# Two-layer transformer trunk with two attention kinds and Strassen-like feed-forward layers

A Trainium2 kernel in Tile, and a series of changes to it. Each change is traced through the code, then its result is given.

The kernel runs a forgetting-attention block and a latent-attention block, each followed by a squared-ReLU feed-forward layer, and ends with a normalisation. The fp32 operands of the projections are split into a high and a low float32r part, and `three` multiplies them in three matmuls into PSUM banks. Inside `ffn` the functions handed to `at` are sorted by step and rank and then called, and `Engine.call` adds a NoSync edge from each instruction on `tensor`, `vector` and `scalar`, and on `sync` in the steps below 9, to the one written before it on its engine. The residual `x` of layer 0 is parked in the DRAM tile `xmid` and read back by `reload`; layer 1 turns `x` into the token tiles `xtok`. Semaphores and slots come from Tile, with most working tiles in tag `r` of pool `rp` and raw weights in the two slots of tag `raw` or, for `quad`, the eight of tag `q`.

## The inputs

The reference program's inputs, by name, type and shape:

~~~text
x: float32 [1, 512, 1024]
norm_mix_g: float32 [2, 1024]
norm_ffn_g: float32 [2, 1024]
fox_w_in: float32 [1, 1024, 3088]
fox_b_f: float32 [1, 16]
fox_w_out: float32 [1, 1024, 1024]
kv_norm_g: float32 [1024]
mla_w_kv_a: float32 [1024, 320]
mla_kv_a_norm_g: float32 [256]
mla_w_kv_b: float32 [256, 2048]
mla_w_q_a: float32 [1, 1024, 384]
mla_q_a_norm_g: float32 [1, 384]
mla_w_q_b: float32 [1, 384, 1536]
mla_w_out: float32 [1, 1024, 1024]
ffn_w_up: float32 [2, 1024, 4096]
ffn_w_down: float32 [2, 4096, 1024]
final_norm_g: float32 [1024]
~~~

## The kernel

This version passes the check below. Parts that the changes do not touch are left out, as marked.

~~~python
import math
from contextlib import ExitStack
import numpy as np
import concourse.bass as bass
import concourse.tile as tile
from concourse import mybir
from concourse._compat import with_exitstack
from concourse.masks import make_identity
F32 = mybir.dt.float32
F32R = mybir.dt.float32r
I32 = mybir.dt.int32
AF = mybir.ActivationFunctionType
ALU = mybir.AluOpType
P = 128
D = 1024
S = 512
NB = S // P
KD = D // P
FH = 16
FHD = 64
MH = 8
NOPE = 128
ROPE = 64
KVR = 256
QR = 384
DFF = 4096
EPS = 1e-6
QK_SCALES = (FHD**-0.5, 1.0)
SKEW = 3
# ... lines 30 to 33 left out
RSQRT_BITS = 0x5F3759DF
MASK = -3.0e38
HALF = 512
CHUNKS = 3
PRODUCTS = {
    "q1": ("A11", "B11"),
    "q5": ("S1", "T1"),
    "p6": ("S2", "T2"),
    "x3": ("S4", "B22"),
    "x2": ("A12", "B21"),
    "x4": ("A22", "T4"),
    "p7": ("S3", "T3"),
}
STRAIGHT = {"x2": (0, 0), "x3": (0, 1), "x4": (1, 0)}
PATTERN = "U U q1 U q5 U p6 U x3 U x2 U x4 U p7".split()
CLOSING_PATTERN = "U U q1 U U q5 U p6 U U x3 U x2 p7 x4".split()
BEGIN = (0, -1, -1, 0, 1, 2, 3, 4, 4, 5)
V4_BEFORE = (5, 6)
def gain_columns():
    names = [("mix0", 8), ("ffn0", 8), ("kv", 8), ("mix1", 8), ("ffn1", 8), ("kva", 2), ("qa", 3), ("bf", 1)]
    at, out = 0, {}
    for n, w in names:
        out[n] = (at, w)
        at += w
    return out, at
GCOL, NG = gain_columns()
def pieces():
    out = [("f", 128)]
    out += [("qk", 1024)] * 2 + [("v", 1024)] * 4
# ... lines 63 to 67 left out
    out += [("kvb_v", 1024), ("kvb_n", 1024)] + [("qb_r", 384), ("qb_n", 768)] * 2
    out += [("kvb_n", 1024), ("qb_r", 384), ("qb_n", 768), ("kvb_v", 1024), ("qb_r", 384), ("qb_n", 768)]
    out += [("mo", 1024)] * 8
    out += [("ffn1", 1024)] * 32
    return out
PIECES = pieces()
APART = [i for n in ("fo", "mo") for i in [j for j, p in enumerate(PIECES) if p[0] == n][3:5]]
OFFS = np.concatenate([[0], np.cumsum([P * w for _, w in PIECES])]).tolist()
DOWN = OFFS[-1]
@with_exitstack
def trunk(ctx: ExitStack, tc: tile.TileContext, xT, wts, gains, fing, rope, out):
    real = tc.nc
    order = {"on": False, "loads": False, "last": {}}
    class Engine:
        def __init__(self, name):
            self.name, self.engine = name, getattr(real, name)
        def __getattr__(self, op):
            fn = getattr(self.engine, op)
            def call(*args, **kw):
                ins = fn(*args, **kw)
                if order["on"] and (self.name != "sync" or order["loads"]):
                    before = order["last"].get(self.name)
                    if before is not None:
                        tc.add_manual_dep(
                            ins.ins,
                            before,
                            mybir.DependencyInfo(mybir.DependencyClass.NoSync, mybir.DependencyReason.DATA),
                            reason="as written",
                        )
                    order["last"][self.name] = ins.ins.name
                return ins
            return call
    class Core:
        tensor, vector, scalar, sync = (Engine(n) for n in ("tensor", "vector", "scalar", "sync"))
        gpsimd = real.gpsimd
    nc = Core()
    const = ctx.enter_context(tc.tile_pool(name="const", bufs=1))
    wpool = ctx.enter_context(tc.tile_pool(name="wpool", bufs=3))
    rp = ctx.enter_context(tc.tile_pool(name="rp", bufs=RP1))
    tp_ = ctx.enter_context(tc.tile_pool(name="tmp", bufs=8))
    small = ctx.enter_context(tc.tile_pool(name="small", bufs=4))
    keep = ctx.enter_context(tc.tile_pool(name="keep", bufs=1, space=bass.MemoryType.DRAM))
    uid = [0]
    psum = {}
    def stage(name, **tags):
        if psum:
            psum["stack"].close()
        psum["stack"] = ExitStack()
        psum["pool"] = psum["stack"].enter_context(
            tc.tile_pool(name=f"ps_{name}", bufs=1, space=bass.MemoryType.PSUM, reuse_waits="tile")
        )
        psum["tags"] = tags
    def nm(s):
        uid[0] += 1
        return f"{s}{uid[0]}"
    def bank(tag, shape=(P, S)):
        return psum["pool"].tile(list(shape), F32, tag=tag, name=nm(tag), bufs=psum["tags"][tag])
    def rt(shape=(P, S)):
        return rp.tile(list(shape), F32R, tag="r", name=nm("r"))
    def tt(shape=(P, S)):
        return tp_.tile(list(shape), F32, tag="t", name=nm("t"))
    def f32(ap):
        return ap.bitcast(F32)
    mm = nc.tensor.matmul
    stage("fox", acc=3, sc=2, tp=3)
    gsb = const.tile([P, NG], F32, name="gsb")
    nc.scalar.dma_start(gsb, gains)
    ident = const.tile([P, P], F32, name="ident")
    make_identity(real, ident)
    ones = const.tile([P, 1], F32, name="ones")
    nc.vector.memset(ones, 1.0)
    warm = const.tile([P, 1], F32, name="warm")
    nc.scalar.copy(warm, ones)
    maskz = const.tile([P, S], F32, name="maskz")
    nc.gpsimd.memset(maskz, 0.0)
    nc.gpsimd.affine_select(
        out=maskz[:, S - P :], in_=maskz[:, S - P :], pattern=[[-1, P]], compare_op=ALU.is_ge, fill=MASK, base=0, channel_multiplier=1
    )
    def g(name, k=0):
        c = GCOL[name][0] + k
        return gsb[:, c : c + 1]
    def split(src, hi=None, lo=None):
        hi = rt() if hi is None else hi
        lo = rt() if lo is None else lo
        nc.scalar.copy(hi, src)
        nc.vector.tensor_tensor(lo, src, f32(hi), op=ALU.subtract)
        return hi, lo
    state = {"next": 0, "ready": {}}
    def emit_piece(n):
        name, w = PIECES[n]
        raw = wpool.tile([P, 1024], F32, tag="raw", name=nm("raw"), bufs=2)
# ... lines 159 to 165 left out
        hi = wpool.tile([P, 1024], F32R, tag="whi", name=nm("whi"))
        lo = wpool.tile([P, 1024], F32R, tag="wlo", name=nm("wlo"))
# ... lines 168 to 178 left out
    AHEAD = 1
    def piece(expect):
        n = state["next"]
        assert PIECES[n][0] == expect, (PIECES[n], expect)
        state["next"] += 1
        for j in range(n, min(n + 1 + AHEAD, len(PIECES))):
            if j not in state["ready"]:
                emit_piece(j)
        return state["ready"].pop(n)
    def three(dst, whi, wlo, xhi, xlo, start, stop, flip=False):
        if flip:
            mm(dst, xhi, whi, start=start, stop=False)
            mm(dst, xhi, wlo, start=False, stop=False)
            mm(dst, xlo, whi, start=False, stop=stop)
        else:
            mm(dst, whi, xhi, start=start, stop=False)
            mm(dst, whi, xlo, start=False, stop=False)
            mm(dst, wlo, xhi, start=False, stop=stop)
    def blocks(w, nk=KD, at=0):
        if isinstance(w, list):
            return w
        return [tuple(t[:, at + k * P : at + (k + 1) * P] for t in w) for k in range(nk)]
    def linear(dst, w, xs, nk=KD, at=0):
        for k, b in enumerate(blocks(w, nk, at)):
            three(dst, *b, *xs[k], k == 0, k == nk - 1)
    def scaled(x, gname, k):
        hi, lo = rt(), rt()
        nc.scalar.activation(out=hi, in_=x, func=AF.Copy, scale=g(gname, k))
        nc.vector.scalar_tensor_tensor(out=lo, in0=x, scalar=g(gname, k), in1=f32(hi), op0=ALU.mult, op1=ALU.subtract)
        return hi, lo
    def square_sum(acc, x, first, sq=None):
        if first:
            nc.scalar.activation(out=acc, in_=x, func=AF.Square)
        else:
            sq = tt(x.shape) if sq is None else sq
            nc.scalar.activation(out=sq, in_=x, func=AF.Square)
            nc.vector.tensor_tensor(acc, acc, sq, op=ALU.add)
    def rstd_of(acc, dim, mult=1.0, tag="tp"):
        nb = acc.shape[-1] // P
        ss = bank(tag, (P, nb))
        for tb in range(nb):
            mm(ss[:, tb : tb + 1], acc[:, tb * P : (tb + 1) * P], ones, start=True, stop=True)
        return rsqrt_mean(ss, dim, mult)
    def rsqrt_mean(ss, dim, mult=1.0, alone=False):
        nb = ss.shape[-1]
        v, y, a = (small.tile([P, nb], F32, tag=f"rs{j}", name=nm("rs")) for j in range(3))
# ... lines 225 to 239 left out
    def along_tokens(r, tag="tp"):
        nb = r.shape[-1]
        rb = bank(tag, (P, nb * P))
        for tb in range(nb):
            mm(rb[:, tb * P : (tb + 1) * P], r[:, tb : tb + 1].to_broadcast([P, P]), ident, start=True, stop=True)
        return rb
    def rstd_tile(r, tag="tp"):
        rb = along_tokens(r, tag)
        t = small.tile([P, S], F32, tag="rstd", name=nm("rstd"), bufs=2)
        nc.scalar.copy(t, rb)
        return t
    class Filler:
        def __init__(self):
            self.gens = []
            self.done = set()
        def add(self, key, gen):
            self.gens.append((key, gen))
        def run(self, n):
            while n > 0 and self.gens:
                key, gen = self.gens[0]
                c = next(gen, None)
                if c is None:
                    self.gens.pop(0)
                    self.done.add(key)
                else:
                    n -= c
        def until(self, key):
            while key not in self.done:
                self.run(1)
    def linear_gen(dst, w, xs, part=2):
        for k, b in enumerate(blocks(w)):
            three(dst, *b, *xs[k], k == 0, k == KD - 1)
            if (k + 1) % part == 0 and k + 1 < KD:
                yield 3 * part
    def soft_step(scs, n, biases):
        m, rs, r = (small.tile([P, 2], F32, tag=f"sm{j}", name=nm("sm"), bufs=4) for j in range(3))
# ... lines 276 to 288 left out
    def turn_unit(L, i, pth, ptl):
        n = (i + 1) * P
        tp = bank("tp")
        for j in range(i + 1):
            nc.tensor.transpose(tp[:, j * P : (j + 1) * P], L[:, j * P : (j + 1) * P], ident)
        src = tp[:, :n].rearrange("p (j q) -> p j q", q=P)
        nc.scalar.copy(pth[:, i : 4 * i + 1 : 3, :], src)
        nc.vector.tensor_tensor(ptl[:, i : 4 * i + 1 : 3, :], src, f32(pth[:, i : 4 * i + 1 : 3, :]), op=ALU.subtract)
    def attention(pairs, apool, start, scores, values, fill, per_step, out_gen):
        bufs = {}
        def turn(st, e):
            p, i, Ls = st
            if (p, e) not in bufs:
                bufs[p, e] = [apool.tile([P, 13, P], F32R, tag=t, name=nm(t), bufs=3) for t in ("pth", "ptl")]
            turn_unit(Ls[e], i, *bufs[p, e])
# ... lines 304 to 327 left out
    def out_begin(name, tags, outs, ready, part):
        mine = [(bank(t), blocks(piece(name))) for t in tags]
        outs += mine
        for ks in ((0, 2), (2, 4), (4, 6), (6, 7)):
            for pp, w in mine:
                for k in range(*ks):
                    while ready() <= k:
                        yield 1000
                    three(pp, *w[k], *part(k), k == 0, False)
                yield 3 * (ks[1] - ks[0])
    ctxs = []
    with ExitStack() as fx:
        vpool = fx.enter_context(tc.tile_pool(name="fox_v", bufs=12))
        apool = fx.enter_context(tc.tile_pool(name="fox_a", bufs=2))
        dpool = fx.enter_context(tc.tile_pool(name="fox_d", bufs=1, space=bass.MemoryType.DRAM))
# ... lines 343 to 362 left out
        rstd = rstd_tile(r)
        def qk_parts(pp, scale):
            t = tt()
            nc.vector.scalar_tensor_tensor(out=t, in0=pp, scalar=scale, in1=rstd, op0=ALU.mult, op1=ALU.mult)
            return split(t)
        def proj(p):
            res = []
            for scale in QK_SCALES:
                pp = bank("acc")
                yield from linear_gen(pp, piece("qk"), h)
                res.append(qk_parts(pp, scale))
                qk[p] = res
                yield 6
        v2 = {}
        def value_parts(q, tb, src):
            vt = vpool.tile([P, 4, 2, FHD], F32R, tag="v", name=nm("v"))
            src = src.rearrange("p (h d) -> p h d", d=FHD)
            nc.scalar.activation(out=vt[:, :, 0, :], in_=src, func=AF.Copy, scale=r[:, tb : tb + 1])
            nc.vector.scalar_tensor_tensor(
                out=vt[:, :, 1, :], in0=src, scalar=r[:, tb : tb + 1], in1=f32(vt[:, :, 0, :]), op0=ALU.mult, op1=ALU.subtract
            )
            v2[q, tb] = vt
        def forget_sums():
# ... lines 386 to 402 left out
            csc = dpool.tile([FH, S], F32, name="csc")
# ... lines 404 to 434 left out
        def start(p):
            if p:
                fill.until(("qk", p))
            for q in (p, p + 1):
                if q < FH // 2 and q not in nbs:
                    nb = apool.tile([P, 2, S], F32, tag="nb", name=nm("nb"))
                    nc.sync.dma_start(nb, csc[2 * q : 2 * q + 2, :].partition_broadcast(P))
                    nbs[q] = nb
# ... lines 443 to 455 left out
        def values(p, e, pth, ptl):
            if p >= 4:
                fill.until(("v4", 2 + (p - 4) // 2))
            if e == 0:
                ctxs.append(rt())
            cs = f32(ctxs[p])
            hd = 2 * p + e
            cx = bank("tp")
            for j in range(NB):
                w = v2[hd // 4, j][:, hd % 4].rearrange("p a d -> p (a d)")
                mm(cx[:, j * P :], w, pth[:, 4 * j : 3 * j + 4, :], start=j == 0, stop=False)
                mm(cx[:, j * P :], w, ptl[:, 4 * j : 3 * j + 4, :], start=False, stop=j == NB - 1)
            own = slice(e * FHD, (e + 1) * FHD)
            oth = slice((1 - e) * FHD, (2 - e) * FHD)
            nc.scalar.copy(cs[own], cx[oth])
            nc.vector.tensor_tensor(cs[own], cs[own], cx[own], op=ALU.add)
            whole[0] += e
        whole = [0]
        parts = {}
        def split_ctx(p):
            parts[p] = split(f32(ctxs[p]))
# ... lines 477 to 483 left out
        def ctx_part(k):
            if k not in parts:
                split_ctx(k)
            return parts[k]
        def out_gen(tags):
            return out_begin("fo", tags, outs, lambda: whole[0], ctx_part)
        fill.add("out", out_gen(["acc"] * 3))
        fill.run(12)
# ... lines 492 to 494 left out
    def out_proj(name, ctxs, res, outs):
        acc = tt()
        for f in range(KD):
            xf = f32(rt())
            nc.sync.dma_start(xf, res[:, f, :])
            if f < len(outs):
                op, w = outs[f]
                three(op, *w[KD - 1], *ctxs[KD - 1], False, True)
            else:
                op = bank("acc")
                linear(op, piece(name), ctxs)
            nc.vector.tensor_tensor(xf, xf, op, op=ALU.add)
            square_sum(acc, xf, f == 0)
            x.append(xf)
        return acc
    x = []
    acc = out_proj("fo", [parts[k] for k in range(KD)], xT, outs)
    def ffn(acc, layer, tokens, tail, begin):
        gname = f"ffn{layer}"
        base = DOWN + layer * (2 * CHUNKS) * HALF * D
        first = [n for n, _ in PIECES].index(gname)
        assert state["next"] == first, (state["next"], first)
        with ExitStack() as fs:
            rawp = fs.enter_context(tc.tile_pool(name="mlp_raw", bufs=8, reuse_waits="tile"))
            sp = fs.enter_context(tc.tile_pool(name="mlp_s", bufs=4, reuse_waits="tile"))
            h = [scaled(x[k], gname, k) for k in range(KD)]
            s, quads, s1, held, filled = {}, {}, {}, {}, set()
            norm = {}
            seq = [("U", n) for n in range(8)]
            for c in range(CHUNKS):
                n = 8 * (c + 1)
                for what in CLOSING_PATTERN if c == CHUNKS - 1 else PATTERN:
                    if what == "U":
                        seq.append(("U", n))
                        n += 1
                    else:
                        seq += [(what, 2 * c), (what, 2 * c + 1)]
                assert n == 8 * (c + 2)
            due = {}
            def at(step, rank, fn, *args):
                due.setdefault(max(step, -8), []).append((rank, len(due.get(max(step, -8), [])), fn, args))
            posted = {n: m + 1 for m, (what, n) in enumerate(seq) if what == "U"}
            def sub(out, a, b):
                nc.vector.tensor_tensor(out, a, b, op=ALU.subtract)
            whole, los = {}, {}
            def w_cast(m, src, own):
                if own:
                    hi = wpool.tile([P, 1024], F32R, tag="whi", name=nm("whi"))
                    nc.scalar.copy(hi, src())
                    whole[m] = (hi,)
                else:
                    whole[m] = (rt(), rt())
                    for j in range(2):
                        nc.scalar.copy(whole[m][j], src()[:, j * S : (j + 1) * S])
            def w_low(m, src):
                hi = whole[m]
                if len(hi) == 1:
                    lo = wpool.tile([P, 1024], F32R, tag="wlo", name=nm("wlo"))
                    sub(lo, src(), f32(hi[0]))
                    los[m] = [(hi[0][:, j * S : (j + 1) * S], lo[:, j * S : (j + 1) * S]) for j in range(2)]
                else:
                    los[m] = []
                    for j in range(2):
                        lo = rt()
                        sub(lo, src()[:, j * S : (j + 1) * S], f32(hi[j]))
                        los[m].append((hi[j], lo))
            raws = {}
            def load(n):
                raws[n] = wpool.tile([P, 1024], F32, tag="raw", name=nm("raw"), bufs=2)
                nc.sync.dma_start(raws[n], wts[OFFS[n] : OFFS[n] + P * 1024].rearrange("(p w) -> p w", p=P))
            def quad(hf, a, b):
                t = quads[hf, a, b] = rawp.tile([P, 2 * S], F32, tag="q", name=nm("q"))
                o = base + (hf * 4 + a * 2 + b) * P * 2 * S
                nc.sync.dma_start(t, wts[o : o + P * 2 * S].rearrange("(p w) -> p w", p=P))
            def up_mm(m, n):
                up = held["up", n] = bank("up")
                for k in range(KD):
                    hi, lo = (t[:, k % 4 * P : k % 4 * P + P] for t in los[m][k // 4])
                    three(up, hi, lo, *h[k], k == 0, k == KD - 1)
                if n == 0:
                    rs = norm["rs"] = rstd_of(acc, D, tag="go")
                    r2 = norm["r2"] = small.tile([P, NB], F32, tag="r2", name=nm("r2"))
                    nc.gpsimd.tensor_tensor(r2, rs, rs, op=ALU.mult)
                if n == 2 and layer == 0:
                    norm["row"] = rstd_tile(norm["rs"], "go")
            def up_post(n):
                hf, j = divmod(n, HALF // P)
                if j == 0:
                    s[hf] = sp.tile([P, HALF // P, S], F32, tag="s", name=nm("s"))
                dst, up = s[hf][:, j, :], held.pop(("up", n))
                if layer == 0 and hf >= 2 * CHUNKS:
                    nc.vector.scalar_tensor_tensor(out=dst, in0=up, scalar=0.0, in1=norm["row"], op0=ALU.max, op1=ALU.mult)
                else:
                    nc.scalar.activation(out=dst, in_=up, func=AF.Relu)
                nc.scalar.activation(out=dst, in_=dst, func=AF.Square)
            def right(hf, kind):
                q = {f"B{a + 1}{b + 1}": quads.get((hf, a, b)) for a in range(2) for b in range(2)}
                return q["B11" if kind in ("T1", "T2", "T4") else "B12" if kind == "T3" else kind]
            def right_sum(hf, kind):
                b11, b12, b21, b22 = (quads.get((hf, a, b)) for a in range(2) for b in range(2))
                out, x0, x1 = {"T1": (b11, b12, b11), "T2": (b11, b22, b11), "T4": (b11, b21, b11), "T3": (b12, b22, b12)}[kind]
                sub(out, x0, x1)
            def lefts(hf):
                return {f"A{t + 1}{k + 1}": s[hf][:, k::2, t * 256 : (t + 1) * 256] for t in range(2) for k in range(2)}
            def left(hf, kind):
                return lefts(hf)["A21" if kind == "S3" else kind] if kind[0] == "A" or kind == "S3" else s1[hf]
            def left_sum(hf, kind):
                a = lefts(hf)
                if kind == "S1":
                    s1[hf] = sp.tile([P, 2, S // 2], F32, tag="s1", name=nm("s1"), bufs=2)
                    nc.vector.tensor_tensor(s1[hf], a["A21"], a["A22"], op=ALU.add)
                elif kind == "S2":
                    sub(s1[hf], s1[hf], a["A11"])
                elif kind == "S4":
                    sub(s1[hf], a["A12"], s1[hf])
                else:
                    sub(a["A21"], a["A11"], a["A21"])
            acts = {}
            def s_cast(m, hf, kind):
                hi = tt([P, 2, S // 2]).bitcast(F32R)
                nc.scalar.copy(hi, left(hf, kind))
                acts[m] = [hi]
            def s_low(m, hf, kind):
                lo = tt([P, 2, S // 2]).bitcast(F32R)
                sub(lo, left(hf, kind), f32(acts[m][0]))
                acts[m].append(lo)
            def down_mm(m, to, hf):
                kept = to[0] == "p"
                begin, end = (hf == 0, hf == 2 * CHUNKS - 1) if kept else (hf % 2 == 0, hf % 2 == 1)
                if begin:
                    held[to, "bank"] = [bank("keep" if kept else "go") for _ in range(2)]
                lhi, llo = acts.pop(m)
                for b in range(2):
                    t = slice(b * P, (b + 1) * P)
                    for j in range(2):
                        three(held[to, "bank"][b], *los[m][j], lhi[:, j, t], llo[:, j, t], begin and j == 0, end and j == 1, flip=True)
            def add_to(tb, o, src):
                dst, r = tokens[tb][o], norm["r2"][:, tb : tb + 1]
                if layer == 0 and (tb, o) not in filled:
                    nc.vector.tensor_scalar_mul(dst, src, r)
                    filled.add((tb, o))
                else:
                    nc.vector.scalar_tensor_tensor(out=dst, in0=src, scalar=r, in1=dst, op0=ALU.mult, op1=ALU.add)
            def down_post(to):
                for b in range(2):
                    z = held[to, "bank"][b]
                    if to in STRAIGHT:
                        ta, o = STRAIGHT[to]
                        add_to(2 * ta + b, o, z)
                    elif (to, b) not in held:
                        held[to, b] = f32(rt())
                        nc.scalar.copy(held[to, b], z)
                    else:
                        nc.vector.tensor_tensor(held[to, b], held[to, b], z, op=ALU.add)
            def combine(b, part):
                q1, q5 = held["q1", b], held["q5", b]
                def add(out, x0, x1):
                    nc.vector.tensor_tensor(out, x0, x1, op=ALU.add)
                if part == "u2":
                    u2 = held["u2", b] = tt()
                    add(u2, q1, held["p6", "bank"][b])
                elif part == "u3":
                    u3 = held["u3", b] = tt()
                    add(u3, held["u2", b], held["p7", "bank"][b])
                elif part == "c11":
                    add_to(b, 0, q1)
# ... lines 661 to 666 left out
                elif part == "u4":
                    add(held["u3", b], held["u3", b], q5)
                else:
                    add_to(2 + b, 1, held["u3", b])
            for m, (what, n) in enumerate(seq):
                own = m % 2 == 0
                if what == "U":
                    if n == 0:
                        parts_ = state["ready"].pop(first)
                        los[0] = [tuple(t[:, j * S : (j + 1) * S] for t in parts_) for j in range(2)]
                    else:
                        src = lambda i=first + n: raws[i]
                        cast = max(m - 5, min(m - 2, BEGIN[m])) if m < len(BEGIN) else m - 5
                        at(m - 8, 9, load, first + n)
                        at(cast, 6, w_cast, m, src, own)
                        at(cast + 1, 3, w_low, m, src)
                    at(m, 0, up_mm, m, n)
                    at(m + 1, 1, up_post, n)
                    continue
                lk, rk = PRODUCTS[what]
                ready = max(posted[4 * n + j] for j in range(4))
                for key in {"q1": ["00"], "q5": ["01"], "p6": ["11"], "x2": ["10"]}.get(what, []):
                    at(m - 10, 9, quad, n, int(key[0]), int(key[1]))
                if rk[0] == "T":
                    at(m - 6, 4, right_sum, n, rk)
                if lk[0] == "S":
                    assert ready <= m - 4
                    at(max(m - 6, ready), 4.5, left_sum, n, lk)
                src = lambda n=n, rk=rk: right(n, rk)
                at(m - 5, 6, w_cast, m, src, own)
                at(m - 4, 3, w_low, m, src)
                assert ready <= m - 3
                at(max(m - 4, ready), 5, s_cast, m, n, lk)
                at(max(m - 3, ready + 1), 2, s_low, m, n, lk)
                at(m, 0, down_mm, m, what, n)
                if n % 2 and what[0] != "p":
                    at(m + 1, 1, down_post, what)
            begin(at)
            tail(len(seq), max(posted.values()), at, locals())
            for step in sorted(due):
                order["on"], order["loads"] = True, step < 9
                for _, _, fn, args in sorted(due[step], key=lambda d: d[:2]):
                    fn(*args)
            order["on"] = False
            order["last"].clear()
        state["next"] = first + [n for n, _ in PIECES].count(gname)
    stage("mlp0", up=2, go=2, keep=4)
    xmid = keep.tile([P, KD, S], F32, name="xmid")
    xold = x
    def put_away(at):
        for k in range(KD):
            at(1 + k // 2, 9.5, lambda k: nc.sync.dma_start(xmid[:, k, :], xold[k]), k)
    xkeep = keep.tile([P, KD, S], F32, name="xkeep")
    ytok = [[f32(rt()) for _ in range(2)] for _ in range(NB)]
    xnew, hk, hm = {}, {}, {}
    closing = {}
    def close_feature(f):
        if not closing:
            closing["acc"] = tt()
        hk[f] = scaled(xnew[f], "kv", f)
        square_sum(closing["acc"], xnew[f], f == 0)
        hm[f] = scaled(xnew[f], "mix1", f)
        nc.sync.dma_start(xkeep[:, f, :], xnew[f])
    def by_features(e, after, at, fn):
        s, los, load, w_cast, w_low, first, combine = (fn[n] for n in ("s", "los", "load", "w_cast", "w_low", "first", "combine"))
        sh, sl, dn, turned, lows = {}, {}, {}, {}, []
        raws = fn["raws"]
        def hidden(k):
            return s[2 * CHUNKS + k // 4][:, k % 4, :]
        def cast(k):
            sh[k] = rt()
            nc.scalar.copy(sh[k], hidden(k))
        def low(k):
            if k % 4 == 0:
                lows.append(fn["sp"].tile([P, 4, S], F32R, tag="s", name=nm("sl")))
            sl[k] = lows[-1][:, k % 4, :]
            nc.vector.tensor_tensor(sl[k], hidden(k), f32(sh[k]), op=ALU.subtract)
        def reload(f):
            xnew[f] = f32(rt())
            nc.sync.dma_start(xnew[f], xmid[:, f, :])
        def down_mm(m, f):
            dn[f] = bank(("go", "go", "up", "up")[f % 4])
            for k in range(KD):
                hi, lo = (t[:, k % 4 * P : k % 4 * P + P] for t in los[m][k // 4])
                three(dn[f], hi, lo, sh[k], sl[k], k == 0, k == KD - 1)
        def add_x(f, src):
            nc.vector.tensor_tensor(xnew[f], xnew[f], src[f], op=ALU.add)
        def turn(f):
            turned[f] = bank("keep")
            for tb in range(NB):
                nc.tensor.transpose(turned[f][:, tb * P : (tb + 1) * P], ytok[tb][f // 4][:, (f % 4) * P : (f % 4 + 1) * P], ident)
        for k in range(KD):
            at(after + 1 + k // 2, 5, cast, k)
            at(e - 3 + k // 3, 2.5, low, k)
        for f in range(KD):
            m = e + f
            src = lambda i=first + 32 + f: raws[i]
            at(m - 5, 9, load, first + 32 + f)
            at(m - 2, 6, w_cast, m, src, True)
            at(m - 1, 3, w_low, m, src)
            at(m, 0, down_mm, m, f)
            at(m + 1, 1, add_x, f, dn)
            at(e - 1 + f // 2, 9, reload, f)
            t = e + (2, 2, 3, 3, 4, 4, 5, 5)[f]
            at(t, 0.5, turn, f)
            at(t + 1, 1.5, add_x, f, turned)
            if f < 4:
                at(max(t + 1, m + 1), 4, close_feature, f)
        for j, part in enumerate(("u2", "u3", "c11", "c21", "v", "c12", "u4", "c22")):
            for b in range(2):
                at(e + j // 2, 4, combine, b, part)
    ffn(acc, 0, ytok, by_features, put_away)
    for f in range(4, KD):
        close_feature(f)
    acc = closing["acc"]
    stage("mla", acc=3, sc=2, tp=3)
    rpstack = ExitStack()
    rp2 = rpstack.enter_context(tc.tile_pool(name="rp2", bufs=RP2, reuse_waits="tile"))
    def rt2():
        return rp2.tile([P, S], F32R, tag="r2", name=nm("r2"))
    ctxs = []
    with ExitStack() as mx:
        apool = mx.enter_context(tc.tile_pool(name="mla_a", bufs=3))
        cpool = mx.enter_context(tc.tile_pool(name="mla_c", bufs=1))
        cost = cpool.tile([P, S], F32, name="cost")
        sint = cpool.tile([P, S], F32, name="sint")
        nc.sync.dma_start(cost, rope[0])
        nc.sync.dma_start(sint, rope[1])
        def turned(t):
            o = tt()
            for b in range(4):
                nc.scalar.copy(o[b * 32 : (b + 1) * 32], t[(b ^ 1) * 32 : (b ^ 1) * 32 + 32])
            return o
        def roped(t):
            o = turned(t)
            a = tt()
            nc.vector.tensor_tensor(a, t, cost, op=ALU.mult)
            nc.vector.tensor_tensor(o, o, sint, op=ALU.mult)
            nc.vector.tensor_tensor(a, a, o, op=ALU.add)
            return split(a)
        def evac(src):
            t = tt()
            nc.vector.tensor_tensor(t, src, rstd, op=ALU.mult)
            return t
        def squares(blks):
            accl = tt()
            for b, t in enumerate(blks):
                square_sum(accl, t, b == 0)
            return accl
        def normed(blks, rs, gname):
            res = []
            for b, t in enumerate(blks):
                nc.vector.scalar_tensor_tensor(out=t, in0=t, scalar=g(gname, b), in1=rs, op0=ALU.mult, op1=ALU.mult)
                res.append(split(t, rt2(), rt2()))
            return res
        six = [bank(t) for t in ("acc", "sc", "sc", "acc", "tp", "tp")]
        srcs = [hk, hk, hk, hm, hm, hm]
        kv_t, q_t = [], []
# ... lines 825 to 853 left out
        def v_gen(half):
            whi, wlo = piece("kvb_v")
            for tb in range(NB):
                vp = bank("acc")
                t = slice(tb * P, (tb + 1) * P)
                for k in range(2):
                    c = slice(k * S, (k + 1) * S)
                    three(vp, whi[:, c], wlo[:, c], ckv[k][0][:, t], ckv[k][1][:, t], k == 0, k == 1, flip=True)
                vh[half, tb] = split(vp)
                yield 6
        def kn_gen(half):
            w = piece("kvb_n")
            for hd in range(4):
                kp_ = bank("acc")
                linear(kp_, w, ckv, nk=2, at=hd * 2 * P)
                kn[half * 4 + hd] = split(kp_)
                yield 6
        def q_gen(p):
            qp = bank("acc")
            linear(qp, piece("qb_r"), cq, nk=3)
            qr[p] = roped(qp)
            yield 9
            qw = piece("qb_n")
            for e in range(2):
                qp = bank("acc")
                linear(qp, qw, cq, nk=3, at=e * 3 * P)
                qn[2 * p + e] = split(qp)
                yield 9
        def scores(p, i):
# ... lines 883 to 886 left out
            for e in range(2):
                a, b2 = qn[2 * p + e], kn[2 * p + e]
                three(scs[e][:, :n], a[0][:, q], a[1][:, q], b2[0][:, :n], b2[1][:, :n], True, False)
            for a, b2, sp in ((qrh, krh, False), (qrh, krl, False), (qrl, krh, True)):
                for e in range(2):
                    rows = slice(e * ROPE, (e + 1) * ROPE)
                    mm(scs[e][:, :n], a[rows, q], b2[rows, :n], start=False, stop=sp)
            return scs, n, [maskz[:, S - n :]] * 2
        def values(p, e, pth, ptl):
            hd = 2 * p + e
            cx = bank("tp")
            for j in range(NB):
                c = slice((hd % 4) * P, (hd % 4 + 1) * P)
                wh, wl = (v[:, c] for v in vh[hd // 4, j])
                mv = slice(4 * j, 3 * j + 4)
                three(cx[:, j * P :], wh, wl, pth[:, mv, :], ptl[:, mv, :], j == 0, j == NB - 1)
            ctxs.append(split(cx, rt2(), rt()))
        outs = []
# ... lines 905 to 913 left out
        def out_gen(tags):
            return out_begin("mo", tags, outs, lambda: len(ctxs), lambda k: ctxs[k])
        fill.add("out", out_gen(["acc"] * 3))
        fill.run(6)
# ... lines 918 to 920 left out
        fill.until("q0")
        attention(MH // 2, apool, lambda p: fill.until(f"q{p}"), scores, values, fill, FILL2, out_gen)
        fill.until("out2")
    x = []
    acc = out_proj("mo", ctxs, xkeep, outs)
    rpstack.close()
    stage("mlp1", up=2, go=2, keep=4)
    xtok = [[f32(rt()) for _ in range(2)] for _ in range(NB)]
    fpool = ctx.enter_context(tc.tile_pool(name="fin", bufs=1, reuse_waits="tile"))
    gfin = fpool.tile([P, D], F32, name="gfin")
    nc.scalar.dma_start(gfin, fing.partition_broadcast(P))
    sums = fpool.tile([P, 2, NB], F32, name="sums")
    def turn_stream(at):
        turned = {}
        def turn(tb, o):
            turned[tb, o] = bank("keep")
            for j in range(4):
                nc.tensor.transpose(turned[tb, o][:, j * P : (j + 1) * P], x[4 * o + j][:, tb * P : (tb + 1) * P], ident)
        for n, (o, tb) in enumerate((o, tb) for o in range(2) for tb in range(NB)):
            at(1 + n, 0.5, turn, tb, o)
            at(2 + n, 1.5, lambda tb, o: nc.scalar.copy(xtok[tb][o], turned[tb, o]), tb, o)
    def half_sum(tb, o):
        junk = tt()
        nc.scalar.activation(out=junk, in_=xtok[tb][o], func=AF.Square, accum_out=sums[:, o, tb : tb + 1])
    def finish(tb):
        half_sum(tb, 0)
        ss = small.tile([P, 1], F32, tag="ss", name=nm("ss"))
        nc.vector.tensor_tensor(ss, sums[:, 0, tb : tb + 1], sums[:, 1, tb : tb + 1], op=ALU.add)
        rs = rsqrt_mean(ss, D, alone=True)
        for oh in range(2):
            t = tt()
            nc.vector.scalar_tensor_tensor(out=t, in0=xtok[tb][oh], scalar=rs, in1=gfin[:, oh * S : (oh + 1) * S], op0=ALU.mult, op1=ALU.mult)
            q = (nc.sync, nc.gpsimd)[oh]
            q.dma_start(out[tb * P : (tb + 1) * P, oh * S : (oh + 1) * S], t)
    def by_tokens(e, after, at, fn):
        s, los, quads, quad, w_cast, w_low, combine, add_to = (fn[n] for n in ("s", "los", "quads", "quad", "w_cast", "w_low", "combine", "add_to"))
        sh, sl, dn, lows = {}, {}, {}, []
        def hidden(k):
            return s[2 * CHUNKS + k // 4][:, k % 4, :]
        def cast(k):
            sh[k] = rt()
            nc.scalar.copy(sh[k], hidden(k))
        def low(k):
            if k % 4 == 0:
                lows.append(fn["sp"].tile([P, 4, S], F32R, tag="s", name=nm("sl")))
            sl[k] = lows[-1][:, k % 4, :]
            nc.vector.tensor_tensor(sl[k], hidden(k), f32(sh[k]), op=ALU.subtract)
        def block_mm(tb, o):
            dn[tb, o] = bank(("go", "go", "up", "up")[tb])
            t = slice(tb * P, (tb + 1) * P)
            for i in range(4):
                for j in range(2):
                    k = i // 2 * 4 + j * 2 + i % 2
                    three(dn[tb, o], *los["w", o, i][j], sh[k][:, t], sl[k][:, t], i == 0 and j == 0, i == 3 and j == 1, flip=True)
        for k in range(KD):
            at(after + 1 + k // 2, 5, cast, k)
            at(e - 3 + k // 3, 2.5, low, k)
        for o in range(2):
            for i in range(4):
                m = ("w", o, i)
                hf, a = 2 * CHUNKS + i // 2, i % 2
                src = lambda hf=hf, a=a, o=o: quads[hf, a, o]
                due = e - 5 + i if o else e - 1 + i
                at(due - 4, 9, quad, hf, a, o)
                at(due, 6, w_cast, m, src, i % 2 == 0 if o else i == 0)
                at(due + 1, 3, w_low, m, src)
        for n, (o, tb) in enumerate((o, tb) for o in (1, 0) for tb in range(NB)):
# ... lines 988 to 998 left out
def _blk(w, cols):
    a = w[:, cols]
    return a.reshape(a.shape[0] // P, P, a.shape[1]).transpose(1, 0, 2)
def _cols(w, lo, n):
    return _blk(w, slice(lo, lo + n))
def _pack(i):
    W = FH * FHD
# ... lines 1006 to 1017 left out
    parts += [_cols(i["fox_w_out"][0], f * P, P) for f in range(8)]
    def up(layer):
        return [_cols(i["ffn_w_up"][layer], f * P, P) for f in range(DFF // P)]
    def down(layer):
        w = i["ffn_w_down"][layer].reshape(DFF // HALF, 2, 2, P, 2, S)
        return [w[hf, :, a, :, b].transpose(1, 0, 2) for hf in range(DFF // HALF) for a in range(2) for b in range(2)]
# ... lines 1024 to 1049 left out
    def put(name, vec):
        c, w = GCOL[name]
        out[:, c : c + w] = vec.reshape(w, P).T
# ... lines 1053 to 1061 left out
def _rope():
    inv = (np.float32(1.0) / np.float32(10000.0) ** (np.arange(0, ROPE, 2, dtype=np.float32) / np.float32(ROPE))).astype(np.float32)
    ang = np.arange(S, dtype=np.float32)[None, :] * inv[:, None]
    c, s = np.cos(ang), np.sin(ang)
    return np.stack([np.concatenate([c, c, c, c]), np.concatenate([-s, s, -s, s])]).astype(np.float32)
def kernel(**inputs):
# ... lines 1068 to 1078 left out
    args = [nc.dram_tensor(n, a.shape, mybir.dt.from_np(a.dtype), kind="ExternalInput").ap() for n, a in arrays.items()]
    args.append(nc.dram_tensor("out", (S, D), F32, kind="ExternalOutput").ap())
# ... lines 1081 to 1085 left out
~~~

## The check

Each version is built for the chip and then run in the instruction-level simulator with its race detector on. The run must end, and the outputs must be finite and agree with the reference within bounds. A version can fail by a data race (a PSUM bank conflict among them), a semaphore race, a deadlock, NaN or inf, wrong values, a read of memory that it has not written, or a refusal by the build. The simulator fills memory that was never written with NaN and refuses most reads of bytes that still belong to an earlier tile. Tile gives a tile its slot at its first write; tiles of one tag take their slots in the order in which the code first writes them, while other ready work may be reordered; a deadlock over slots is found when the kernel is built.

## Change 1, to the kernel above

~~~diff
--- before.py
+++ after.py
@@ -47,7 +47,6 @@
 STRAIGHT = {"x2": (0, 0), "x3": (0, 1), "x4": (1, 0)}
 PATTERN = "U U q1 U q5 U p6 U x3 U x2 U x4 U p7".split()
 CLOSING_PATTERN = "U U q1 U U q5 U p6 U U x3 U x2 p7 x4".split()
-BEGIN = (0, -1, -1, 0, 1, 2, 3, 4, 4, 5)
 V4_BEFORE = (5, 6)
 def gain_columns():
     names = [("mix0", 8), ("ffn0", 8), ("kv", 8), ("mix1", 8), ("ffn1", 8), ("kva", 2), ("qa", 3), ("bf", 1)]
@@ -77,7 +76,7 @@
 @with_exitstack
 def trunk(ctx: ExitStack, tc: tile.TileContext, xT, wts, gains, fing, rope, out):
     real = tc.nc
-    order = {"on": False, "loads": False, "last": {}}
+    order = {"on": False, "last": {}}
     class Engine:
         def __init__(self, name):
             self.name, self.engine = name, getattr(real, name)
@@ -85,7 +84,7 @@
             fn = getattr(self.engine, op)
             def call(*args, **kw):
                 ins = fn(*args, **kw)
-                if order["on"] and (self.name != "sync" or order["loads"]):
+                if order["on"]:
                     before = order["last"].get(self.name)
                     if before is not None:
                         tc.add_manual_dep(
@@ -98,8 +97,8 @@
                 return ins
             return call
     class Core:
-        tensor, vector, scalar, sync = (Engine(n) for n in ("tensor", "vector", "scalar", "sync"))
-        gpsimd = real.gpsimd
+        tensor, vector, scalar = (Engine(n) for n in ("tensor", "vector", "scalar"))
+        sync, gpsimd = real.sync, real.gpsimd
     nc = Core()
     const = ctx.enter_context(tc.tile_pool(name="const", bufs=1))
     wpool = ctx.enter_context(tc.tile_pool(name="wpool", bufs=3))
@@ -509,7 +508,7 @@
         return acc
     x = []
     acc = out_proj("fo", [parts[k] for k in range(KD)], xT, outs)
-    def ffn(acc, layer, tokens, tail, begin):
+    def ffn(acc, layer, tokens, tail, begin=None):
         gname = f"ffn{layer}"
         base = DOWN + layer * (2 * CHUNKS) * HALF * D
         first = [n for n, _ in PIECES].index(gname)
@@ -518,6 +517,8 @@
             rawp = fs.enter_context(tc.tile_pool(name="mlp_raw", bufs=8, reuse_waits="tile"))
             sp = fs.enter_context(tc.tile_pool(name="mlp_s", bufs=4, reuse_waits="tile"))
             h = [scaled(x[k], gname, k) for k in range(KD)]
+            if begin:
+                begin()
             s, quads, s1, held, filled = {}, {}, {}, {}, set()
             norm = {}
             seq = [("U", n) for n in range(8)]
@@ -676,10 +677,9 @@
                         los[0] = [tuple(t[:, j * S : (j + 1) * S] for t in parts_) for j in range(2)]
                     else:
                         src = lambda i=first + n: raws[i]
-                        cast = max(m - 5, min(m - 2, BEGIN[m])) if m < len(BEGIN) else m - 5
                         at(m - 8, 9, load, first + n)
-                        at(cast, 6, w_cast, m, src, own)
-                        at(cast + 1, 3, w_low, m, src)
+                        at(m - 5, 6, w_cast, m, src, own)
+                        at(m - 4, 3, w_low, m, src)
                     at(m, 0, up_mm, m, n)
                     at(m + 1, 1, up_post, n)
                     continue
@@ -701,10 +701,9 @@
                 at(m, 0, down_mm, m, what, n)
                 if n % 2 and what[0] != "p":
                     at(m + 1, 1, down_post, what)
-            begin(at)
             tail(len(seq), max(posted.values()), at, locals())
             for step in sorted(due):
-                order["on"], order["loads"] = True, step < 9
+                order["on"] = True
                 for _, _, fn, args in sorted(due[step], key=lambda d: d[:2]):
                     fn(*args)
             order["on"] = False
@@ -712,10 +711,8 @@
         state["next"] = first + [n for n, _ in PIECES].count(gname)
     stage("mlp0", up=2, go=2, keep=4)
     xmid = keep.tile([P, KD, S], F32, name="xmid")
-    xold = x
-    def put_away(at):
-        for k in range(KD):
-            at(1 + k // 2, 9.5, lambda k: nc.sync.dma_start(xmid[:, k, :], xold[k]), k)
+    for k in range(KD):
+        nc.sync.dma_start(xmid[:, k, :], x[k])
     xkeep = keep.tile([P, KD, S], F32, name="xkeep")
     ytok = [[f32(rt()) for _ in range(2)] for _ in range(NB)]
     xnew, hk, hm = {}, {}, {}
@@ -775,7 +772,7 @@
         for j, part in enumerate(("u2", "u3", "c11", "c21", "v", "c12", "u4", "c22")):
             for b in range(2):
                 at(e + j // 2, 4, combine, b, part)
-    ffn(acc, 0, ytok, by_features, put_away)
+    ffn(acc, 0, ytok, by_features)
     for f in range(4, KD):
         close_feature(f)
     acc = closing["acc"]
@@ -930,15 +927,13 @@
     gfin = fpool.tile([P, D], F32, name="gfin")
     nc.scalar.dma_start(gfin, fing.partition_broadcast(P))
     sums = fpool.tile([P, 2, NB], F32, name="sums")
-    def turn_stream(at):
-        turned = {}
-        def turn(tb, o):
-            turned[tb, o] = bank("keep")
-            for j in range(4):
-                nc.tensor.transpose(turned[tb, o][:, j * P : (j + 1) * P], x[4 * o + j][:, tb * P : (tb + 1) * P], ident)
-        for n, (o, tb) in enumerate((o, tb) for o in range(2) for tb in range(NB)):
-            at(1 + n, 0.5, turn, tb, o)
-            at(2 + n, 1.5, lambda tb, o: nc.scalar.copy(xtok[tb][o], turned[tb, o]), tb, o)
+    def turn_stream():
+        for tb in range(NB):
+            for o in range(2):
+                pp = bank("keep")
+                for j in range(4):
+                    nc.tensor.transpose(pp[:, j * P : (j + 1) * P], x[4 * o + j][:, tb * P : (tb + 1) * P], ident)
+                nc.scalar.copy(xtok[tb][o], pp)
     def half_sum(tb, o):
         junk = tt()
         nc.scalar.activation(out=junk, in_=xtok[tb][o], func=AF.Square, accum_out=sums[:, o, tb : tb + 1])
~~~

The change drops `BEGIN`, takes `sync` out of the as-written chaining, and issues the `xmid` stores and the `turn_stream` work before the ordered steps instead of inside them. Two things are to be checked: whether the earlier `w_cast` and `w_low` tiles of tag `r` get slots without a circular wait, and whether every `reload` from `xmid` follows its store with `sync` unchained.

The last readers of `x` are the eight `xmid` stores and `scaled` in layer 0, and the transposes of `turn_stream` in layer 1. All are written before the first step, outside every chain. Tiles of tag `r` are first written in code order, so the eight `xtok` tiles precede any `w_cast` tile of layer 1. In the steps of `seq`, `w_cast` and `w_low` use `r` only for odd `m`: two `hi` at `m - 5`, two `lo` at `m - 4`, so at most 4 + 4 + 2 = 10 are live in written order. Layer 0 reaches 16 for `h` plus 10, or 34 with `x` still held; layer 1 reaches 16 + 8 + 10 = 34. Unedited later steps of layer 1 hold 16 + 8 + 4 for `q1` and `q5` + 10 = 38 in the same pool at the same offsets, and a cast short of slots would wait only for the next step's matmuls, whose operands are written before it, so no circle forms.

`xmid` is a tile, and each store is written before `ffn`, while `reload` runs at steps 73 to 76. Tile records the write and gives the read a wait on the store's completion semaphore. The Trainium skill's page "DMA: Bandwidth & Descriptors" says that only this semaphore orders such a pair, so unchaining `sync` loses nothing.

Verdict: it passes the check.

Result: the version passed the check.

## Change 2, to the kernel above

~~~diff
--- before.py
+++ after.py
@@ -701,10 +701,9 @@
                 at(m, 0, down_mm, m, what, n)
                 if n % 2 and what[0] != "p":
                     at(m + 1, 1, down_post, what)
-            begin(at)
             tail(len(seq), max(posted.values()), at, locals())
             for step in sorted(due):
-                order["on"], order["loads"] = True, step < 9
+                order["on"] = True
                 for _, _, fn, args in sorted(due[step], key=lambda d: d[:2]):
                     fn(*args)
             order["on"] = False
~~~

The change removes the call `begin(at)` from `ffn` and no longer sets `order["loads"]` in the step loop. Two things are to be checked: whether `xmid` and `xtok` are still written before `reload` and `add_to` read them, and whether the `sync` DMAs of the first steps obtain their slots without a deadlock under the guard in `Engine.call`.

`put_away` and `turn_stream` do nothing but register calls through `at`, and `begin(at)` was the line that ran them. Without it the eight calls of `nc.sync.dma_start(xmid[:, k, :], xold[k])` are never made, so no byte of `xmid` is written. `by_features` still schedules `reload` for all eight features at steps 73 to 76, and each reads `xmid[:, f, :]` into `xnew[f]`, which `add_x` adds to. The read takes memory that was never written, which the simulator fills with NaN. A chip would take arbitrary HBM bytes in place of the residual, so the fault is a real one.

`xtok` is a second fault: its copies are gone too, and in layer 1 `add_to` reads `dst` as `in1`. Layer 0 comes first, so `xmid` is met first.

`order["loads"]` keeps its initial `False`, so the guard skips every `sync` instruction. A `load` waiting for one of the two `raw` slots holds no DMA but a later `load` behind it, and the first steps build without a circle. The values of `xmid` decide.

Verdict: it produces NaN or inf.

Result: the version produced NaN or inf.

~~~text
NonfiniteError: xmid_2857 has 65536 nan elements, 100%
~~~

## Change 3, to the kernel above

~~~diff
--- before.py
+++ after.py
@@ -573,7 +573,7 @@
                     three(up, hi, lo, *h[k], k == 0, k == KD - 1)
                 if n == 0:
                     rs = norm["rs"] = rstd_of(acc, D, tag="go")
-                    r2 = norm["r2"] = small.tile([P, NB], F32, tag="r2", name=nm("r2"))
+                    r2 = norm["r2"] = small.tile([P, NB], F32, tag="r2", name=nm("r2"), bufs=1)
                     nc.gpsimd.tensor_tensor(r2, rs, rs, op=ALU.mult)
                 if n == 2 and layer == 0:
                     norm["row"] = rstd_tile(norm["rs"], "go")
@@ -704,10 +704,10 @@
             begin(at)
             tail(len(seq), max(posted.values()), at, locals())
             for step in sorted(due):
-                order["on"], order["loads"] = True, step < 9
+                order["on"] = ("tensor", "vector", "scalar") + ("sync",) * (step < 9)
                 for _, _, fn, args in sorted(due[step], key=lambda d: d[:2]):
                     fn(*args)
-            order["on"] = False
+            order["on"] = ()
             order["last"].clear()
         state["next"] = first + [n for n, _ in PIECES].count(gname)
     stage("mlp0", up=2, go=2, keep=4)
~~~

The change gives tag `r2` in `small` one slot and makes `order["on"]` a tuple of engine names, no longer assigning `order["loads"]`. Two things are to be checked: whether the early `load`, `quad` and `put_away` DMAs stay free of deadlock under the unedited guard in `Engine.call`, and whether layer 0's last read of `r2` can finish before layer 1's first write.

The guard reads `order["on"] and (self.name != "sync" or order["loads"])`. A non-empty tuple is true and `()` is false, and the names inside it are never looked at. `order["loads"]` keeps its initial `False`, so `tensor`, `vector` and `scalar` are chained as written and `sync` is not chained at any step. The `load` of n = 3 may wait for the `w_low` of n = 1 at step 0 without stopping an early `quad` or a `put_away` DMA. The six early `quad` tiles fit in eight slots, and the `put_away` stores need only `x`. Fewer edges with the same tag order leave no circle.

`r2` is made only where `n == 0`, so once a layer; `rt2` uses the same tag name in another pool. Layer 0 reads it in `add_to`, last in the closing `combine` at step 77. Those reads are on `vector` and need nothing of layer 1. Layer 1 writes its `r2` on unchained `gpsimd` from `rs`, which descends from `xnew`, and so from the `ytok` tiles that those reads produced. The write waits for a release that comes, and one slot suffices.

Verdict: it passes the check.

Result: the version passed the check.

## Change 4, on top of change 1

~~~diff
--- before.py
+++ after.py
@@ -97,8 +97,8 @@
                 return ins
             return call
     class Core:
-        tensor, vector, scalar = (Engine(n) for n in ("tensor", "vector", "scalar"))
-        sync, gpsimd = real.sync, real.gpsimd
+        tensor, vector, scalar, sync = (Engine(n) for n in ("tensor", "vector", "scalar", "sync"))
+        gpsimd = real.gpsimd
     nc = Core()
     const = ctx.enter_context(tc.tile_pool(name="const", bufs=1))
     wpool = ctx.enter_context(tc.tile_pool(name="wpool", bufs=3))
~~~

The change wraps `sync` in `Engine`, so its DMAs are chained in written order through every step of `ffn`. Two things are to be checked: whether each `reload` in `by_features` gets its slot of tag `r` without needing a `load` chained behind it, and whether each `load` and `quad` gets its slot of tag `raw` or `q` without needing a DMA chained behind it.

The version it starts from tests only `if order["on"]:`, so wrapping `sync` chains it through all steps, the last ones of layer 0 included. There `e` is 74. The 16 tiles of `h` are finished at step 67, and the 8 `sh` and 8 `xnew` tiles ask for no more than those 16. No `reload` needs a later `load` for its slot of `r`.

The layer's `quad` DMAs end at step 59, with slots freed by earlier `right_sum` and `w_low` calls. The eight closing loads share two `raw` slots, so that of f = 7, step 76, needs the slot of f = 5; f = 6 holds the other. The slot of f = 5 is freed after its `w_cast` at step 77, rank 6, and its `w_low` at step 78.

On `scalar` that `w_cast` is chained behind `close_feature(0)`, step 77, rank 4, which writes the first `hk` tile of tag `r`. In tag order this tile follows `xnew[7]`, written by `reload(7)`. Step 76 writes `reload(7)` directly after the waiting `load`, and the chain holds it there. Each waits for the other, and the build cannot continue.

Verdict: it deadlocks.

Result: the version deadlocked.

~~~text
DeadlockException: Deadlock detected!
Tile raw1150_5336 (needed by I-5337, InstDMACopy from kernel.py::86) is waiting for a slot of tag 'raw' of pool 'wpool' (bufs=2); all of that tag's slots are held by raw1137_5248, raw1143_5288.
If the tiles on a line above must be live at the same time, raise bufs= for their tag or give some of them another tag.
  line 1076, in kernel: with tile.TileContext(nc) as tc:
~~~

## Change 5, to the kernel above

~~~diff
--- before.py
+++ after.py
@@ -676,10 +676,9 @@
                         los[0] = [tuple(t[:, j * S : (j + 1) * S] for t in parts_) for j in range(2)]
                     else:
                         src = lambda i=first + n: raws[i]
-                        cast = max(m - 5, min(m - 2, BEGIN[m])) if m < len(BEGIN) else m - 5
                         at(m - 8, 9, load, first + n)
-                        at(cast, 6, w_cast, m, src, own)
-                        at(cast + 1, 3, w_low, m, src)
+                        at(m - 5, 6, w_cast, m, src, own)
+                        at(m - 4, 3, w_low, m, src)
                     at(m, 0, up_mm, m, n)
                     at(m + 1, 1, up_post, n)
                     continue
~~~

The change schedules the first up-projection casts at `m - 5` and their low parts at `m - 4`, no longer delayed by `BEGIN`. Two things are to be checked: whether early `w_cast` and `w_low` tiles of tag `r` get slots while `x`, `h` and `xtok` hold theirs, and whether `put_away` DMAs chained behind `load` can free `x` without a circular wait.

In the steps of `seq`, `w_cast` and `w_low` take `r` tiles only for odd `m`: two `hi` at `m - 5`, two `lo` at `m - 4`, freed by the matmuls of step `m`. In written order an even step ends with 4 + 4 + 2 = 10. In layer 0 `ytok` is still unwritten, so `x`, `h` and these make 8 + 16 + 10 = 34. In layer 1 `turn` frees `x[0]` to `x[3]` at step 4 and the rest at step 8, while `xtok` gains one tile a step from step 2; steps 2, 4, 6 and 8 end with 35, 33, 35 and 33. Unedited lines hold 16 + 8 + 4 for `q1` and `q5` + 10 = 38 from step 16 on at the same offsets, so the pool covers the early casts; one short of slots would wait only for the next step's matmuls, whose operands are written before it.

The stores of `x[0]` and `x[1]`, step 1, are chained behind the `load` of n = 9, which waits for the `w_low` of n = 7 at step 3. Those of `x[6]` and `x[7]` follow the `load` of n = 10, which waits for the `w_low` of n = 8 at step 4. `scalar` and `vector` reach both with every `x` tile still held, within the 34. Six early `quad` tiles fit eight slots. No circle closes.

Verdict: it passes the check.

Result: the version passed the check.
